# A change to a kernel

A Trainium2 kernel in raw Bass. Each change is traced through the code before it is run; then its result is given, and at the end why.

## The inputs

From the reference program:

~~~python
D_MODEL = 1024
BATCH = 1
SEQ = 1024
DEPTH = 2
GRID_W = 64
CTX_LEN = 256
HEAD_DIM = 64
ATT_WIDTH = D_MODEL // 2
ATT_HEADS = ATT_WIDTH // HEAD_DIM
LRU_WIDTH = D_MODEL // 2
LRU_BLOCKS = 8
LRU_BLOCK = LRU_WIDTH // LRU_BLOCKS
LRU_CONV = 4
LRU_PAD = (2, 1)
LRU_C = 8.0
IN_WIDTH_EVEN = 3 * ATT_WIDTH + 2 * LRU_WIDTH
WIN_ROWS_MAX = 8
WIN_COLS = 16
Q_ROWS = 2
SC_WIDTH = D_MODEL
SC_CONV = 3
SC_PAD = (1, 1)
FFN_HIDDEN = ((8 * D_MODEL + 3 * 256 - 1) // (3 * 256)) * 256
N_EVEN = (DEPTH + 1) // 2
N_ODD = DEPTH // 2
EPS = 1e-6
kernel_name = "hybrid_na_rglru_shortconv_dit"
_drawn_inputs = setup_inputs
def setup_inputs(seed: int = 0) -> dict:
    key = jax.random.key(seed)
    ks = iter(jax.random.split(key, 32))
    D = D_MODEL
    f32 = jnp.float32
    def nrm(shape, s):
        return s * jax.random.normal(next(ks), shape, f32)
    u = jax.random.uniform(next(ks), (N_EVEN, 2, LRU_WIDTH), f32, minval=0.9, maxval=0.999)
    p = u ** (1.0 / LRU_C)
    lam = jnp.log(p) - jnp.log1p(-p)
    return {
        "x": nrm((BATCH, SEQ, D), 1.0),
        "c": nrm((BATCH, D), 1.0),
        "ctx": nrm((BATCH, CTX_LEN, D), 1.0),
        "c_ctx": nrm((D,), 1.0),
        "mod_w": nrm((DEPTH, D, 6 * D), D ** -0.5),
        "mod_b": nrm((DEPTH, 6 * D), 0.02),
        "norm1_g": 1.0 + nrm((DEPTH, D), 0.05),
        "norm2_g": 1.0 + nrm((DEPTH, D), 0.05),
        "ffn_w_gu": nrm((DEPTH, D, 2 * FFN_HIDDEN), D ** -0.5),
        "ffn_w_down": nrm((DEPTH, FFN_HIDDEN, D), FFN_HIDDEN ** -0.5),
        "e_w_in": nrm((N_EVEN, D, IN_WIDTH_EVEN), D ** -0.5),
        "e_w_out": nrm((N_EVEN, ATT_WIDTH + LRU_WIDTH, D), (ATT_WIDTH + LRU_WIDTH) ** -0.5),
        "e_conv_w": nrm((N_EVEN, LRU_CONV, LRU_WIDTH), LRU_CONV ** -0.5),
        "e_conv_b": nrm((N_EVEN, LRU_WIDTH), 0.02),
        "e_lru_wr": nrm((N_EVEN, 2, LRU_BLOCKS, LRU_BLOCK, LRU_BLOCK), LRU_BLOCK ** -0.5),
        "e_lru_br": nrm((N_EVEN, 2, LRU_WIDTH), 0.02),
        "e_lru_wi": nrm((N_EVEN, 2, LRU_BLOCKS, LRU_BLOCK, LRU_BLOCK), LRU_BLOCK ** -0.5),
        "e_lru_bi": nrm((N_EVEN, 2, LRU_WIDTH), 0.02),
        "e_lru_lam": lam,
        "e_rpb": nrm((N_EVEN, ATT_HEADS, 2 * WIN_ROWS_MAX - 1, 2 * WIN_COLS - 1), 0.1),
        "o_w_in": nrm((N_ODD, D, 3 * SC_WIDTH), D ** -0.5),
        "o_conv_w": nrm((N_ODD, SC_CONV, SC_WIDTH), SC_CONV ** -0.5),
        "o_w_out": nrm((N_ODD, SC_WIDTH, D), SC_WIDTH ** -0.5),
        "final_g": 1.0 + nrm((D,), 0.05),
    }
def setup_inputs(seed=0):
    import zlib
    import numpy as np
    out = dict(_drawn_inputs(seed))
    spreads = {}
    factors = {'norm2_g': 2.744, 'e_lru_br': 8.0, 'e_lru_bi': 8.0, 'e_rpb': 8.0}
    for name, (base, spread) in spreads.items():
        noise = np.random.default_rng([zlib.crc32(name.encode()), seed]).standard_normal(out[name].shape)
        drawn = base * np.exp(spread * noise) if base else spread * noise
        out[name] = jnp.asarray(drawn.astype(out[name].dtype))
    for name, factor in factors.items():
        out[name] = (out[name] * factor).astype(out[name].dtype)
    return out
~~~

## The kernel

This version passes the check below. Parts that the changes do not touch are left out, as marked.

~~~python
from contextlib import ExitStack
import concourse.bass as bass
from concourse import mybir
ALU = mybir.AluOpType
ACT = mybir.ActivationFunctionType
AX_X = mybir.AxisListType.X
F32 = mybir.dt.float32
F32R = mybir.dt.float32r
P = 128
EPS = 1e-6
FAR = 1e30
GRID = 64
HALF = 512
UNIT = 1024
# ... lines 15 to 26 left out
def backbone(nc, t):
    x, context, out = t["x"], t["ctx"], t["out"]
    _, SEQ, D = x.shape
    CTX = context.shape[1]
    FT = D // P
    TT = SEQ // P
    CT = CTX // P
    KEYS = CTX + SEQ
    LT = t["e_conv_b"].shape[1] // P
    HID = t["ffn_w_down"].shape[1]
    ROUNDS = HID // (2 * P)
    _, HEADS, NR, NC = t["e_rpb"].shape
    MODS = 6
# ... lines 40 to 42 left out
    with es:
# ... lines 44 to 47 left out
        def at(kb, name, shape, dt=F32):
            with ExitStack() as s:
                if kb:
                    s.enter_context(nc.sbuf_tensor("below_" + name, [P, int(kb * 256)], F32))
                return s.enter_context(nc.sbuf_tensor(name, shape, dt))
        h_spill = nc.dram_tensor("h_spill", (P, FT, SEQ), F32, kind="Internal").ap()
        q_spill = nc.dram_tensor("q_spill", (LT, P, SEQ), F32, kind="Internal").ap()
        k_spill = nc.dram_tensor("k_spill", (LT, P, KEYS), F32, kind="Internal").ap()
# ... lines 56 to 59 left out
        q_raw = at(21, "q_raw", [P, SEQ])
        v_raw = at(25, "v_raw", [P, TT + CT, P])
        y_f = at(32, "y_f", [P, LT, SEQ])
        r_f = at(48, "r_f", [P, LT, SEQ])
        pt_hi0 = at(64, "pt_hi0", [P, 4, 7, P], F32R)
        pt_lo0 = at(78, "pt_lo0", [P, 4, 7, P], F32R)
        low_ctx = at(92, "low_ctx", [P, HEADS * TT])
        low_all = at(92.25, "low_all", [P, HEADS * TT])
        sums = at(92.5, "sums", [P, HEADS * TT])
        inv = at(92.75, "inv", [P, HEADS * TT])
        inv_rows = at(93, "inv_rows", [P, HALF])
        act_hi = keep("act_hi", [P, FT, SEQ], F32R)
        mod_ring = at(0, "mod_ring", [P, 4, UNIT])
        mod_row = at(16, "mod_row", [2, 2, UNIT])
        act_lo = keep("act_lo", [P, FT, SEQ], F32R)
        w_hi4 = keep("w_hi4", [P, 4, UNIT], F32R)
        w_lo4 = keep("w_lo4", [P, 4, UNIT], F32R)
        raw = keep("raw", [P, 2, UNIT])
        ident = keep("ident", [P, P])
        ones = keep("ones", [P, P])
        mod_bias = keep("mod_bias", [P, 2 * MODS, FT])
        mods = keep("mods", [P, 2 * MODS, FT])
# ... lines 82 to 93 left out
        h = at(0, "h", [P, FT, SEQ])
        w_hi2 = at(32, "w_hi2", [P, 2, UNIT], F32R)
        w_lo2 = at(40, "w_lo2", [P, 2, UNIT], F32R)
# ... lines 97 to 104 left out
        far_rows = at(96, "far_rows", [P, HEADS * NR * GRID * GRID // (4 * P)])
        rpb_neg = at(99.75, "rpb_neg", [HEADS * NR, NC])
        hid_hi = at(64, "hid_hi", [P, 2, SEQ], F32R)
        hid_lo = at(72, "hid_lo", [P, 2, SEQ], F32R)
        silu_g = at(80, "silu_g", [P, 2, HALF])
        hid_f = at(84, "hid_f", [P, 2, HALF])
        mod_in_f = at(88, "mod_in_f", [P, 2, UNIT])
        mod_acc_f = at(60, "mod_acc_f", [P, UNIT])
        z_hi = at(64, "z_hi", [P, 2, SEQ], F32R)
        z_lo = at(72, "z_lo", [P, 2, SEQ], F32R)
        cg_sb = at(80, "cg_sb", [P, 2, HALF])
        conv_t = at(84, "conv_t", [P, SEQ])
        z_f = at(88, "z_f", [P, 2, HALF])
        t_pad = at(92, "t_pad", [P, SEQ + 2])
# ... lines 119 to 124 left out
        mod_in_p = [at(kb, f"mod_in_p{j}", [P, UNIT]) for j, kb in enumerate((32, 36, 58, 62))]
        mod_acc_p = at(44, "mod_acc_p", [P, UNIT])
        g_gelu = at(40, "g_gelu", [P, SEQ])
# ... lines 128 to 133 left out
        EDGE = 14 * GRID
        MID = 10 * GRID
        MID0 = EDGE + CTX
        WIDE = MID + CTX
        assert WIDE == 896 and WIDE <= UNIT
        q_st = at(0, "q_st", [P, 2, SEQ], F32R)
        k_hi = at(8, "k_hi", [P, 2, KEYS], F32R)
        k_lo = at(18, "k_lo", [P, 2, KEYS], F32R)
        probs = [at(28 + 3.5 * j, f"probs{j}", [P, WIDE]) for j in range(3)]
        pt_hi = [pt_hi0, at(38.5, "pt_hi1", [P, 4, 7, P], F32R)]
        pt_lo = [pt_lo0, at(52.5, "pt_lo1", [P, 4, 7, P], F32R)]
        bias_t = at(66.5, "bias_t", [P, 2, MID0 + MID])
# ... lines 146 to 155 stand in the diff
        U_F0 = U_O + 2 * FT
        U_S = U_F0 + 6 * ROUNDS
        U_F1 = U_S + 4 * FT
        U_END = U_F1 + 6 * ROUNDS
        s_par, s_ident, s_turn, s_par_t = sem("par_landed"), sem("ident_made"), sem("x_turned"), sem("par_turned")
        s_cond, s_param = sem("cond_ready"), sem("par_placed")
        s_x = [sem(f"x_landed{j}") for j in range(TT + CT)]
        s_xpa, s_xpd = sem("x_placed_by_act"), sem("x_placed_by_dve")
        s_mod = [sem(f"mod_landed{j}") for j in range(4)]
        s_modmm, s_modrow, s_modt, s_modset = sem("mod_summed"), sem("mod_row_ready"), sem("mod_turned"), sem("mod_set")
        s_mu = (sem("mod_unit_landed0"), sem("mod_unit_landed1"))
        s_mp = [sem(f"mod_part_landed{j}") for j in range(4)]
        s_macc, s_mfin, s_mset = sem("mod_unit_added"), sem("mod_totals_ready"), sem("mod_vector_set")
        s_const = sem("constants_ready")
        s_raw = (sem("raw_landed0"), sem("raw_landed1"))
        s_hi, s_split = sem("unit_hi"), sem("unit_split")
# ... lines 172 to 181 left out
        s_rst, s_rin = sem("lru_stored"), sem("lru_reloaded")
        s_v, s_vev = sem("v_done"), sem("v_evacuated")
        s_ylh, s_yll = sem("lru_hi"), sem("lru_lo")
# ... lines 185 to 190 left out
        s_hraw, s_hd, s_hstep = sem("qk_landed"), sem("qk_split"), sem("qk_hi")
        s_sc, s_min, s_exp = sem("scores_done"), sem("min_ready"), sem("probs_ready")
# ... lines 193 to 195 left out
        s_pv, s_moved, s_fold = sem("pv_done"), sem("y_low_part_moved"), sem("y_folded")
        s_yf, s_yh, s_yl = sem("y_scaled"), sem("y_hi"), sem("y_lo")
# ... lines 198 to 209 left out
        NORMS = ([(h, 0, HALF, 0, mods, SH1), (h, 1, HALF, 0, mods, SH1), (ctx_t, 0, CTX, 1, mods_ctx, SH1)]
                 + [(h, a, HALF, 2, mods, SH2) for a in (0, 1)]
                 + [(h, a, HALF, 3, mods, MODS + SH1) for a in (0, 1)]
                 + [(h, a, HALF, 4, mods, MODS + SH2) for a in (0, 1)]
                 + [(h, a, HALF, None, None, None) for a in (0, 1)])
        N_X, N_CTX, N_F0, N_S, N_F1, N_END = 0, 2, 3, 5, 7, 9
        def cols(n):
            a, half, w, *_ = NORMS[n]
            return slice(half * HALF, half * HALF + w)
        SPREAD = (6, 5, 7) + (6,) * 8
        PAR = dict(n1=0, n2=16, nf=32, conv_w=40, conv_b=56, br=60, bi=68, lam=76, short_w=84, c=108)
        def window(b):
            lo = [min(max(r - 4, 0), SEQ // GRID - 8) for r in (2 * b, 2 * b + 1)]
# ... lines 223 to 225 left out
        STEPS = TT * HEADS
        BLOCKS = STEPS // 4
# ... lines 228 to 252 left out
        def used_o(j):
            return s_out, j + 1
# ... lines 255 to 264 left out
        def _(sp):
            w_in, w_out = t["e_w_in"][0], t["e_w_out"][0]
            AW = LT * P
            def load_unit(u, parity, src):
                if not isinstance(u, int) or u >= 2:
                    sp.wait_ge(s_split, u - 1)
                    if not isinstance(u, int):
                        alone(sp)
                dst = raw[:, parity, :]
                if len(src.shape) == 3:
                    dst = dst.rearrange("p (k m) -> p k m", k=src.shape[1])
                sp.dma_start(dst, src).then_inc(s_raw[parity], 16)
# ... lines 277 to 317 left out
            sp.dma_start(inner, rpb_neg[:, 7:23].rearrange("p (a k) -> p a k", a=1).to_broadcast([HEADS * NR, GRID - 15, 16])).then_inc(s_wide, 16)
# ... lines 319 to 359 left out
            def load_bias(head):
                for a in range(2):
                    for lo, r, n in ((0, 1 - a, 14), (MID0 + a * GRID, 3, 8)):
                        sp.dma_start(bias_t[64 * a:64 * a + 64, head % 2, lo:lo + n * GRID].rearrange("p (j c) -> p j c", c=GRID),
                                     rpb_wide[head, r:r + n].rearrange("j c k -> c j k")).then_inc(s_bias[head % 2], 16)
# ... lines 365 to 381 left out
            sp.wait_ge(s_hd, 1)
# ... lines 383 to 388 left out
            for j in range(LT):
                sp.dma_start(r_f[:, j, :], r_spill[j]).then_inc(s_rin, 16)
            for head in range(2, HEADS):
                if head % 2 == 0:
                    sp.wait_ge(s_vp, 2 * (head // 2))
                    load_values(head // 2)
                sp.wait_ge(s_hd, head)
                load_head(head)
                sp.wait_ge(s_min, 8 * (head - 1))
                load_bias(head)
            sp.wait_ge(s_sc, STEPS)
            sp.dma_start(h[:, 0:3, :], h_spill[:, 0:3, :]).then_inc(s_reload[0], 16)
            sp.dma_start(h[:, 3:6, :], h_spill[:, 3:6, :]).then_inc(s_reload[1], 16)
            sp.wait_ge(s_pt, STEPS)
# ... lines 403 to 433 left out
        def _(pool):
# ... lines 435 to 440 left out
            nc.gpsimd.memset(ones[:], 1.0).then_inc(s_ident, 1)
            nc.gpsimd.memset(far_rows[:], FAR).then_inc(s_far, 1)
            pool.wait_ge(s_rpb, 16)
            nc.gpsimd.tensor_scalar(rpb_neg[:], rpb_neg[:], -1.0, None, ALU.mult).then_inc(s_neg, 1)
            pool.sem_inc(s_rfree, 1)
            pool.wait_ge(s_ident, 3)
            def split(u, slot, parity, free=None):
                w_hi, w_lo = w_slot(slot)
                pool.wait_ge(s_raw[parity], 8 * u + (16 - 8 * parity))
                if free is not None:
                    pool.wait_ge(*free)
                nc.gpsimd.tensor_tensor(w_hi, raw[:, parity, :], ones[:, 0:1].to_broadcast([P, UNIT]),
                                        ALU.mult).then_inc(s_hi, 1)
                pool.wait_ge(s_hi, u + 1)
                nc.gpsimd.tensor_tensor(w_lo, raw[:, parity, :], w_hi, ALU.subtract).then_inc(s_split, 1)
            def store_lru(i):
                pool.wait_ge(s_lru, i + 2)
                nc.gpsimd.dma_start(r_spill[i], lru_q[:, 0, 0:SEQ]).then_inc(s_rst, 16)
                pool.wait_ge(s_rst, 16 * (i + 1))
                pool.sem_inc(s_rfree, 1)
            for j in range(4):
                split(j, j, j % 2)
# ... lines 463 to 467 left out
            for i in range(1, LT):
                for j in range(4):
                    split(4 * i + j, j, j % 2, used_p(i - 1, j))
                    if j == 1 and i >= 2:
                        store_lru(i - 2)
            for j in range(4):
                split(U_V + j, j, j % 2, used_p(LT - 1, j))
# ... lines 475 to 484 left out
            def high(dst, src, n):
                return nc.gpsimd.tensor_tensor(dst, src, ones[:, 0:1].to_broadcast([P, n]), ALU.mult)
            def split_head(head, part):
                slot = head % 2
                k_from, q_from = (k_raw0, q_raw0) if head < 2 else (k_raw, q_raw)
                if part == 0:
                    pool.wait_ge(s_hraw, 64 * (head + 1))
                    if head >= 2:
                        pool.wait_ge(s_sc, 8 * (head - 1))
                    high(k_hi[:, slot, :], k_from[:], KEYS).then_inc(s_hstep, 1)
                    high(q_st[:, slot, :], q_from[:], SEQ).then_inc(s_hstep, 1)
                    pool.wait_ge(s_hstep, 3 * head + 2)
                    return
                nc.gpsimd.tensor_tensor(k_lo[:, slot, :], k_from[:], k_hi[:, slot, :], ALU.subtract).then_inc(s_hstep, 1)
                pool.wait_ge(s_hstep, 3 * head + 3)
                nc.gpsimd.tensor_tensor(q_st[64:P, slot, :], q_from[64:P, :], q_st[64:P, slot, :], ALU.subtract).then_inc(s_hd, 1)
                pool.wait_ge(s_hd, head + 1)
            def split_values(pair):
                slot = pair % 2
                pool.wait_ge(s_vraw, 16 * (pair + 1))
                if pair >= 2:
                    pool.wait_ge(s_pv, 4 * (pair - 1))
                own = (slice(0, 64), slice(64, P))
                for hh in range(2):
                    steps.run(nc.gpsimd.tensor_tensor(v_st[hh][:, slot, :, own[hh]], v_raw[:, :, own[hh]],
                                                      ones[:, 0:64].rearrange("p (a c) -> p a c", a=1).to_broadcast([P, V_TILES, 64]), ALU.mult))
                for hh in range(2):
                    nc.gpsimd.tensor_tensor(v_st[hh][:, slot, :, own[1 - hh]], v_raw[:, :, own[hh]],
                                            v_st[hh][:, slot, :, own[hh]], ALU.subtract).then_inc(s_vp, 1)
                pool.wait_ge(s_vp, 2 * (pair + 1))
            def y_scaled(g):
                pool.wait_ge(s_fold, g + 1)
                pool.wait_ge(s_invr, g + 1)
                y = y_f[block_of(g)]
                nc.gpsimd.tensor_tensor(y, y, inv_rows[block_of(g)[0], :], ALU.mult).then_inc(s_yf, 1)
                pool.wait_ge(s_yf, g + 1)
            def y_low(g):
# ... lines 522 to 535 stand in the diff
            for part in range(2):
                split_head(1, part)
            split_values(0)
# ... lines 539 to 566 stand in the diff
                out_weight(j)
            for j in range(6):
                split(U_F0 + j, j, j % 2, used_o(12 + j) if j < 4 else None)
            with pool.Fori(1, ROUNDS) as i:
                for j in range(6):
                    split(6 * i + (U_F0 + j), j, j % 2, used_f(0, i - 1, j))
            for j in range(8):
                split(U_S + j, j % 4, j % 2, used_f(0, ROUNDS - 1, j) if j < 4 else used_s(0, j - 4))
            with pool.Fori(1, FT // 2) as i:
                for j in range(8):
                    split(8 * i + (U_S + j), j % 4, j % 2, used_s(i - 1, j + 4) if j < 4 else used_s(i, j - 4))
            for j in range(6):
                split(U_F1 + j, j, j % 2, used_s(FT // 2 - 1, j + 4) if j < 4 else used_f(0, ROUNDS - 1, j))
            with pool.Fori(1, ROUNDS) as i:
                for j in range(6):
                    split(6 * i + (U_F1 + j), j, j % 2, used_f(1, i - 1, j))
        @block.tensor
        def _(pe):
            def product(dst, w, x_hi, x_lo, first, last):
                w_hi, w_lo = w
                pe.matmul(dst, w_hi, x_hi, start=first, stop=False)
                pe.matmul(dst, w_lo, x_hi, start=False, stop=False)
                return pe.matmul(dst, w_hi, x_lo, start=False, stop=last)
            def columns(dst, slot, a_hi, a_lo, sl, norm=None):
                w_hi, w_lo = w_slot(slot)
                for k in range(FT):
                    if norm is not None:
                        pe.wait_ge(s_norm, 8 * norm + k + 1)
                    w = (w_hi[:, k * P:(k + 1) * P], w_lo[:, k * P:(k + 1) * P])
                    mm = product(dst, w, a_hi[:, k, sl], a_lo[:, k, sl], k == 0, k == FT - 1)
                return mm
            def norm_sum(n):
                pe.wait_ge(s_sum, 8 * (n + 1))
                for j in range(NORMS[n][2] // P):
                    mm = pe.matmul(bank[:, 7, j:j + 1], sumsq[:, j * P:(j + 1) * P], ones[:, 0:1], start=True, stop=True)
                mm.then_inc(s_ss, 1)
            def norm_spread(n):
                pe.wait_ge(s_rstd, n + 1)
                for j in range(NORMS[n][2] // P):
                    mm = pe.matmul(bank[:, SPREAD[n], j * P:(j + 1) * P], ones[:, :], diag[:, j, :], start=True, stop=True)
                mm.then_inc(s_bc, 1)
            def mod_totals(n, acc):
                pe.wait_ge(s_macc, 8 * n + 10)
                for m in range(FT):
                    mm = pe.matmul(bank[:, 7, m:m + 1], acc[:, m * P:(m + 1) * P], ones[:, 0:1], start=True, stop=True)
                mm.then_inc(s_mfin, 1)
            def out_groups(n0, group, norm=None, mod=None):
                for idx in range(16):
                    half, m = divmod(idx, FT)
                    pe.wait_ge(s_hup, n0 + idx + 1)
                    group(half, m, bank[:, 4 + m % 2, :]).then_inc(s_out, 1)
                    if mod is not None and idx == 12:
                        mod_totals(mod, mod_acc_f)
                    if norm is not None and idx == 9:
                        norm_sum(norm)
                    if norm is not None and norm != N_END and idx == 11:
                        norm_spread(norm)
                if norm is not None and norm != N_END:
                    norm_sum(norm + 1)
# ... lines 626 to 632 left out
            for tt in range(TT + CT):
# ... lines 634 to 637 left out
                for f in range(FT):
                    b = 2 * (tt % 2) + f // 4
                    mm = pe.transpose(bank[:, b, (f % 4) * P:(f % 4 + 1) * P], x_in[:, tt, f * P:(f + 1) * P], ident[:])
                    if f % 4 == 3:
                        mm.then_inc(s_turn, 1)
# ... lines 643 to 646 left out
            for u in range(2 * FT):
                c, k = divmod(u, FT)
                pe.wait_ge(s_mod[k % 4], c * 32 + 16 * (k // 4 + 1))
                for a in range(2):
                    mm = pe.matmul(bank[0:2, 2 * c + a, :], cond[:, k, :], mod_ring[:, k % 4, a * HALF:(a + 1) * HALF],
                                   start=(k == 0), stop=(k == FT - 1))
                mm.then_inc(s_modmm, 1)
# ... lines 654 to 657 left out
            for c in range(2):
# ... lines 659 to 661 left out
                for m in range(FT):
                    mm = pe.transpose(bank[:, 4, 2 * (c * FT + m):2 * (c * FT + m) + 2], mod_row[:, c, m * P:(m + 1) * P],
                                      ident[0:2, 0:2])
                mm.then_inc(s_modt, 1)
            pe.wait_ge(s_modset, 2 * 2)
            def project_in(i):
                for g, (unit, part) in enumerate(GROUPS):
                    if part == 0:
                        pe.wait_ge(s_split, 4 * i + unit + 1)
                    pe.wait_ge(s_projev, 10 * i + g + 1)
                    if part == 2:
                        mm = columns(bank[:, g % 5, 0:CTX], unit, ctx_hi, ctx_lo, slice(0, CTX), N_CTX)
                    else:
                        mm = columns(bank[:, g % 5, :], unit, act_hi, act_lo, slice(part * HALF, (part + 1) * HALF), part)
                    mm.then_inc(s_proj, 1)
# ... lines 677 to 694 left out
            for n, tt in enumerate(V_ORDER):
                if n >= 4:
                    pe.wait_ge(s_vev, n - 3)
                a_hi, a_lo, c0 = (act_hi, act_lo, tt * P) if tt < TT else (ctx_hi, ctx_lo, (tt - TT) * P)
                for k in range(FT):
                    if n == 0 and k % 2 == 0:
                        pe.wait_ge(s_split, U_V + k // 2 + 1)
                    w_hi, w_lo = w_slot(k // 2)
                    sl = slice((k % 2) * HALF, (k % 2 + 1) * HALF)
                    mm = product(bank[:, n % 4, :], (a_hi[:, k, c0:c0 + P], a_lo[:, k, c0:c0 + P]),
                                 w_hi[:, sl], w_lo[:, sl], k == 0, k == FT - 1)
                mm.then_inc(s_v, 1)
# ... lines 707 to 710 left out
            def scores(s):
                hd, b = divmod(s, TT)
                k0, wide = window(b)
                if b == 0:
                    pe.wait_ge(s_hd, hd + 1)
                if s:
                    pe.wait_ge(s_min, s)
# ... lines 718 to 722 left out
                for dst, src, n in parts:
                    out_ = bank_f[:, dst:dst + n]
                    pe.matmul(out_, q, k_hi[:, hd % 2, src:src + n], start=True, stop=False)
                    mm = pe.matmul(out_, q, k_lo[:, hd % 2, src:src + n], start=False, stop=True)
                mm.then_inc(s_sc, 1)
            def turn_probs(s):
# ... lines 729 to 734 left out
                for n in sorted(tiles):
                    mm = pe.transpose(bank[:, 2 + 2 * (s % 2) + n // 4, n % 4 * P:(n % 4 + 1) * P], p[:, tiles[n]:tiles[n] + P], ident[:])
                mm.then_inc(s_pt, 1)
            def inverse_spread(g):
# ... lines 739 to 741 left out
                for j in range(4):
                    mm = pe.transpose(bank[:, 7, j * P:(j + 1) * P], inv[:, 4 * g + j:4 * g + j + 1].to_broadcast([P, P]), ident[:])
                mm.then_inc(s_spread, 1)
            def values(g, part):
                hd, buf, every = g // 2, g % 2, spans(g % 2)
                if part == 0:
                    pe.wait_ge(s_ptl, 4 * g + 4)
                    if g % 4 == 0:
                        pe.wait_ge(s_vp, 2 * (g // 4 + 1))
                    if g:
                        pe.wait_ge(s_fold, g)
                for n in range(3 * part, min(3 * part + 3, len(every))):
                    to, tile, i0, i1 = every[n]
                    w, out_ = v_st[hd % 2][:, hd // 2 % 2, tile, :], bank[:, 6, i0 * P:i1 * P]
                    pe.matmul(out_, w, pt_hi[buf][:, i0:i1, to, :], start=n == 0, stop=False)
# ... lines 757 to 762 stand in the diff
                if j >= 5 and j % 4 == 1:
                    inverse_spread((j - 5) // 4)
                if j >= 6 and j % 4 != 1:
# ... lines 766 to 789 stand in the diff
                for q in range(4):
                    half, tile = divmod(q, 2)
                    pe.wait_ge(s_hidf, 4 * i + (q0 + q + 1))
                    for a in range(2):
                        if half == 0:
                            pe.wait_ge(s_split, 6 * i + (u0 + 2 * tile + a + 1))
                        columns(bank[:, 2 * tile + a, :], 2 * tile + a, act_hi, act_lo,
                                slice(half * HALF, (half + 1) * HALF), norm_in + half).then_inc(s_gu, 1)
                        if first and q == 0 and a == 0:
                            norm_spread(norm_in + 1)
                def down(half, m, dst):
                    if m == 0:
                        pe.wait_ge(s_split, 6 * i + (u0 + 6))
                        pe.wait_ge(s_hid, 4 * i + (q0 + 2 * half + 2))
                    sl = slice(half * HALF, (half + 1) * HALF)
                    for k in range(2):
                        w_hi, w_lo = w_slot(4 + k)
                        w = (w_hi[:, m * P:(m + 1) * P], w_lo[:, m * P:(m + 1) * P])
                        mm = product(dst, w, hid_hi[:, k, sl], hid_lo[:, k, sl], k == 0, k == 1)
                    return mm
                out_groups(16 * i + OUT_F[layer], down, norm_out, mod)
            ffn_round(0, 0, U_F0, N_F0, mod=LT, first=True)
            with pe.Fori(1, MODS) as i:
                ffn_round(0, i, U_F0, N_F0, mod=i + LT)
            with pe.Fori(MODS, ROUNDS - 1) as i:
                ffn_round(0, i, U_F0, N_F0)
            ffn_round(0, ROUNDS - 1, U_F0, N_F0, N_S)
            def short_round(i, norm_out=None, first=False):
                for tile in range(2):
                    n = 4 * i + 2 * tile
                    for g, (unit, half) in enumerate(((0, 0), (1, 0), (0, 1), (1, 1), (2, 0), (2, 1))):
                        if half == 0:
                            pe.wait_ge(s_split, 8 * i + (U_S + 3 * tile + unit + 1))
# ... lines 823 to 828 left out
                        columns(bank[:, g % 4, :], (3 * tile + unit) % 4, act_hi, act_lo,
                                slice(half * HALF, (half + 1) * HALF), N_S + half).then_inc(s_sg, 1)
                        if first and tile == 0 and g == 0:
                            norm_spread(N_S + 1)
                def down(half, m, dst):
                    if m == 0:
                        pe.wait_ge(s_split, 8 * i + (U_S + 8))
                        pe.wait_ge(s_z, 4 * i + half + 3)
                    sl = slice(half * HALF, (half + 1) * HALF)
                    for k in range(2):
                        w_hi, w_lo = w_slot(2 + k)
                        w = (w_hi[:, m * P:(m + 1) * P], w_lo[:, m * P:(m + 1) * P])
                        mm = product(dst, w, z_hi[:, k, sl], z_lo[:, k, sl], k == 0, k == 1)
                    return mm
                out_groups(16 * i + OUT_S, down, norm_out)
# ... lines 844 to 855 left out
            for tt in range(TT):
# ... lines 857 to 863 left out
                for f in range(FT):
                    b = 2 * (tt % 2) + f // 4
                    mm = pe.matmul(bank[:, b, (f % 4) * P:(f % 4 + 1) * P], h[:, f, tt * P:(tt + 1) * P], gain_diag[:, f, :],
                                   start=True, stop=True)
                    if f % 4 == 3:
                        mm.then_inc(s_fturn, 1)
# ... lines 870 to 872 left out
        def _(act):
            def square(n, f, ready=None):
                src, half, w, *_ = NORMS[n]
                if ready is not None:
# ... lines 877 to 884 left out
            def modulate(n, f):
                _, half, w, gain, shift, which = NORMS[n]
                act.wait_ge(s_scal, 8 * n + f + 1)
                dst = (ctx_hi if n == N_CTX else act_hi)[:, f, cols(n)]
                nc.scalar.activation(dst, scaled[:, (8 * n + f) % 3, 0:w], ACT.Identity, bias=shift[:, which, f:f + 1]).then_inc(s_nhi, 1)
# ... lines 890 to 915 left out
            for tt in range(TT + CT):
                dst = h[:, 0:4, tt * P:(tt + 1) * P] if tt < TT else ctx_t[:, 0:4, (tt - TT) * P:(tt - TT + 1) * P]
                act.wait_ge(s_turn, 2 * tt + 1)
                nc.scalar.copy(dst, bank[:, 2 * (tt % 2), :].rearrange("p (f c) -> p f c", c=P)).then_inc(s_xpa, 1)
# ... lines 920 to 927 left out
            for c in range(2):
                act.wait_ge(s_modmm, 4 + FT * (c + 1))
                for a in range(2):
                    nc.scalar.copy(mod_row[:, c, a * HALF:(a + 1) * HALF], bank[0:2, 2 * c + a, :]).then_inc(s_modrow, 1)
# ... lines 932 to 939 left out
            for i in range(LT):
# ... lines 941 to 943 left out
                for g, (unit, part) in enumerate(GROUPS[:8]):
                    out_of(g)
                    w = CTX if part == 2 else HALF
                    if unit == 0:
                        dst = 2 if part == 2 else CTX + 5 + part * HALF
                        nc.scalar.copy(x_pad[:, dst:dst + w], bank[:, g % 5, 0:w]).then_inc(s_projev, 1)
# ... lines 950 to 952 left out
                    o = 2 * (unit - 1) + part
                    nc.scalar.activation(qk_out[:, o, 0:w], bank[:, g % 5, 0:w], ACT.Copy,
                                         scale=-(64 ** -0.5) if unit == 1 else 1.0).then_inc(s_projev, 1)
                    act.wait_ge(s_projev, 10 * i + (5 + g + 1))
                    at0 = 0 if part == 2 else (CTX if unit == 2 else 0) + part * HALF
                    dst = (q_spill if unit == 1 else k_spill)[i, :, at0:at0 + w]
                    act.dma_start(dst, qk_out[:, o, 0:w]).then_inc(s_qk, 16)
# ... lines 960 to 982 left out
            for n, tt in enumerate(V_ORDER):
# ... lines 984 to 986 left out
                nc.scalar.copy(v_tok[:, n % 5, :], bank[:, n % 4, :]).then_inc(s_vev, 1)
                act.wait_ge(s_vev, n + 1)
                act.dma_start(v_spill[:, tt, :], v_tok[:, n % 5, :]).then_inc(s_vst[n % 5], 16)
            def exps(s):
                w = width(s) + CTX
                act.wait_ge(s_min, s + 1)
                nc.scalar.activation(probs[s % 3][:, 0:w], probs[s % 3][:, 0:w], ACT.Exp, bias=low_all[:, s:s + 1], scale=-1.0,
                                     accum_out=sums[:, s:s + 1]).then_inc(s_exp, 1)
            def turned_high(s):
# ... lines 996 to 1000 left out
                if i == 0 and g >= 2:
                    act.wait_ge(s_pv, g - 1)
                act.wait_ge(s_pt, s + 1)
                o = (2 + 2 * (s % 2)) * HALF
                nc.scalar.copy(pt_hi[g % 2][:, i, 0:n, :], bank_f[:, o:o + n * P].rearrange("p (c n) -> p c n", n=P)).then_inc(s_pth, 1)
            def inverse_rows(g):
                rows = block_of(g)[0]
                act.wait_ge(s_spread, g + 1)
                if g:
                    act.wait_ge(s_yf, g)
                nc.scalar.copy(inv_rows[rows, :], bank[rows, 7, :]).then_inc(s_invr, 1)
            def y_high(g):
                act.wait_ge(s_yf, g + 1)
                nc.scalar.copy(act_hi[block_of(g)], y_f[block_of(g)]).then_inc(s_yh, 1)
# ... lines 1015 to 1023 stand in the diff
                    low_part_moved(j // 4 - 2)
                if j >= 6 and j % 4 == 2 and j < STEPS + 6:
                    inverse_rows((j - 6) // 4)
                if j >= 11 and j % 4 == 3:
                    y_high((j - 11) // 4)
            act.wait_ge(s_const, 4)
            norm_pair(N_F0, 0)
            def ffn_round(layer, i):
                q0 = 4 * ROUNDS * layer
                for q in range(4):
                    half, tile = divmod(q, 2)
                    act.wait_ge(s_gu, 8 * i + (2 * q0 + 2 * q + 1))
# ... lines 1036 to 1038 left out
                    nc.scalar.copy(hid_hi[:, tile, half * HALF:(half + 1) * HALF], hid_f[:, q % 2, :]).then_inc(s_hidh, 1)
# ... lines 1040 to 1044 left out
            def short_round(i):
                for tile in range(2):
                    n = 4 * i + 2 * tile
                    for half in range(2):
                        act.wait_ge(s_sg, 12 * i + (6 * tile + 2 * half + 1))
                        nc.scalar.copy(cg_sb[:, half, :], bank[:, 2 * half, :]).then_inc(s_cg, 1)
                    for half in range(2):
                        act.wait_ge(s_zf, n + half + 3)
                        nc.scalar.copy(z_hi[:, tile, half * HALF:(half + 1) * HALF], z_f[:, half, :]).then_inc(s_zh, 1)
# ... lines 1054 to 1069 left out
        def _(dve):
# ... lines 1071 to 1082 left out
            def inverse_rms(n):
# ... lines 1084 to 1091 left out
                for j in range(w):
                    last = V.tensor_scalar(diag[:, j, :], ident[:], std[:, 1, j:j + 1], None, ALU.mult)
                last.then_inc(s_rstd, 1)
            def scale(n, f):
# ... lines 1096 to 1099 left out
                V.scalar_tensor_tensor(out=scaled[:, (8 * n + f) % 3, 0:w], in0=src[:, f, cols(n)], scalar=gains[:, gain, f:f + 1],
                                       in1=bank[:, SPREAD[n], 0:w], op0=ALU.mult, op1=ALU.mult).then_inc(s_scal, 1)
            def low(n, f):
                _, _, w, _, shift, which = NORMS[n]
                dve.wait_ge(s_nhi, 8 * n + f + 1)
                a_hi, a_lo = (ctx_hi, ctx_lo) if n == N_CTX else (act_hi, act_lo)
                V.scalar_tensor_tensor(out=a_lo[:, f, cols(n)], in0=scaled[:, (8 * n + f) % 3, 0:w], scalar=shift[:, which, f:f + 1],
                                       in1=a_hi[:, f, cols(n)], op0=ALU.add, op1=ALU.subtract).then_inc(s_norm, 1)
            def apply_norm(n, between=lambda f: None):
                scale(n, 0)
                scale(n, 1)
                for f in range(FT):
                    low(n, f)
                    if f + 2 < FT:
                        scale(n, f + 2)
                    between(f)
            def update(n0, idx, gate):
# ... lines 1117 to 1123 stand in the diff
                if k == 0:
                    dve.wait_ge(s_mfin, n + 1)
                    ins = V.tensor_scalar(acc[:], ring[:, 0, :], cond[:, 0, 0:1], None, ALU.mult)
                else:
                    dve.wait_ge(s_macc, 8 * n + (k + 2))
                    ins = V.scalar_tensor_tensor(out=acc[:], in0=ring[:, k % 2, :], scalar=cond[:, k, 0:1], in1=acc[:],
                                                 op0=ALU.mult, op1=ALU.add)
                ins.then_inc(s_macc, 1)
            def mod_set(n, row):
                dve.wait_ge(s_mfin, n + 2)
                V.tensor_tensor(mods[:, bass.ds(row, 1), :].rearrange("p a f -> p (a f)"), bank[:, 7, 0:FT],
                                mod_bias[:, bass.ds(row, 1), :].rearrange("p a f -> p (a f)"), ALU.add).then_inc(s_mset, 1)
            def set_gains(*sets):
                for k, src, which, g in sets:
                    last = V.scalar_tensor_tensor(out=gains[:, k, :], in0=src[:, which, :], scalar=1.0, in1=par[:, g:g + FT],
                                                  op0=ALU.add, op1=ALU.mult)
                last.then_inc(s_const, 1)
            def last_updates(n0, gate, n):
                for f in range(FT):
                    if n == N_F0 and f in (0, 3, 6):
                        dve.wait_ge(s_reload[f // 3], 16)
                    update(n0, f, gate)
# ... lines 1146 to 1148 left out
                update(n0, FT, gate)
                update(n0, FT + 1, gate)
                inverse_rms(n)
                update(n0, FT + 2, gate)
                add_squares(n + 1, 0)
                add_squares(n + 1, 1)
                def between(f):
                    if f + 3 < FT:
                        update(n0, FT + f + 3, gate)
# ... lines 1158 to 1173 left out
            for tt in range(TT + CT):
                dst = h[:, 4:8, tt * P:(tt + 1) * P] if tt < TT else ctx_t[:, 4:8, (tt - TT) * P:(tt - TT + 1) * P]
                dve.wait_ge(s_turn, 2 * tt + 2)
                V.tensor_copy(dst, bank[:, 2 * (tt % 2) + 1, :].rearrange("p (f c) -> p f c", c=P)).then_inc(s_xpd, 1)
            dve.wait_ge(s_param, 2)
            lam = par[:, PAR["lam"]:PAR["lam"] + 8]
            steps.run(V.tensor_scalar(sp_t[:, 2, :], lam, -1.0, None, ALU.mult))
            V.tensor_tensor(sp_t[:, 0, :], sp_t[:, 2, :], lam, ALU.max).then_inc(s_const, 1)
            steps.run(V.tensor_scalar(half_b[:], par[:, PAR["br"]:PAR["br"] + 16], 0.5, None, ALU.mult))
# ... lines 1183 to 1186 left out
            for c in range(2):
                dve.wait_ge(s_modt, c + 1)
                summed = bank[:, 4, 2 * c * FT:2 * (c + 1) * FT].rearrange("p (m j) -> p m j", j=2)
                for j, dst in enumerate((mods, mods_ctx)):
                    V.tensor_tensor(dst[:, c, :], summed[:, :, j], mod_bias[:, c, :], ALU.add).then_inc(s_modset, 1)
            dve.wait_ge(s_modset, 2 * 2)
            set_gains((0, mods, SC1, PAR["n1"]), (1, mods_ctx, SC1, PAR["n1"]))
# ... lines 1194 to 1200 left out
            steps.run(V.tensor_tensor(y, e, y, ALU.mult))
            steps.run(V.tensor_tensor(y2, y, y, ALU.mult))
            steps.run(V.tensor_scalar(acc, y2, 1.0 / 17, 1.0 / 15, ALU.mult, ALU.add))
            for k in (13, 11, 9, 7, 5, 3, 1):
                steps.run(V.tensor_tensor(acc, acc, y2, ALU.mult))
                steps.run(V.tensor_scalar(acc, acc, 1.0 / k, None, ALU.add))
            steps.run(V.tensor_tensor(acc, acc, y, ALU.mult))
            steps.run(V.tensor_scalar(sp_t[:, 2, :], sp_t[:, 2, :], 0.0, 2.0, ALU.max, ALU.mult))
            steps.run(V.scalar_tensor_tensor(out=sp2[:], in0=acc, scalar=4.0, in1=sp_t[:, 2, :], op0=ALU.mult, op1=ALU.add))
            V.tensor_scalar(sp4[:], sp2[:], -2.0, None, ALU.mult).then_inc(s_const, 1)
# ... lines 1211 to 1235 left out
            def recur(i):
# ... lines 1237 to 1256 left out
                V.scalar_tensor_tensor(out=lru_q[:, 0, 0:SEQ], in0=lru_i[:, 0, 0:SEQ], scalar=0.5, in1=g_gelu[:],
                                       op0=ALU.mult, op1=ALU.mult).then_inc(s_lru, 1)
# ... lines 1259 to 1271 left out
            def logits(s):
# ... lines 1273 to 1291 left out
                V.tensor_tensor_reduce(out=probs[s % 3][:, 0:w], in0=bank_f[:, 0:w], in1=bias_t[:, hd % 2, at0:at0 + w],
                                       scale=1.0, scalar=far, op0=ALU.add, op1=ALU.min,
                                       accum_out=low_all[:, s:s + 1]).then_inc(s_min, 1)
# ... lines 1295 to 1297 left out
            def turned_low(s):
# ... lines 1299 to 1302 left out
                V.tensor_tensor(pt_lo[g % 2][:, i, 0:n, :], bank_f[:, o:o + n * P].rearrange("p (c n) -> p c n", n=P),
                                pt_hi[g % 2][:, i, 0:n, :], ALU.subtract).then_inc(s_ptl, 1)
# ... lines 1305 to 1318 left out
            def hidden(layer, i, mod=None):
                q0 = 4 * ROUNDS * layer
                for q in range(4):
# ... lines 1322 to 1324 left out
                    V.tensor_tensor(hid_f[:, q % 2, :], silu_g[:, q % 2, :], bank[:, 2 * tile + 1, :], ALU.mult).then_inc(s_hidf, 1)
                    dve.wait_ge(s_hidh, 4 * i + (q0 + q + 1))
                    sl = slice(half * HALF, (half + 1) * HALF)
                    V.tensor_tensor(hid_lo[:, tile, sl], hid_f[:, q % 2, :], hid_hi[:, tile, sl], ALU.subtract).then_inc(s_hid, 1)
# ... lines 1329 to 1354 left out
            def short(i):
                for tile in range(2):
                    n, g = 4 * i + 2 * tile, 12 * i + 6 * tile
                    for half in range(2):
                        dve.wait_ge(s_cg, n + half + 1)
                        dve.wait_ge(s_sg, g + (2 * half + 2))
                        V.tensor_tensor(t_pad[:, 1 + half * HALF:1 + (half + 1) * HALF], cg_sb[:, half, :],
                                        bank[:, 2 * half + 1, :], ALU.mult).then_inc(s_t, 1)
# ... lines 1363 to 1370 left out
                    for half in range(2):
                        sl = slice(half * HALF, (half + 1) * HALF)
                        dve.wait_ge(s_sg, g + (5 + half))
                        V.tensor_tensor(z_f[:, half, :], conv_t[:, sl], bank[:, half, :], ALU.mult).then_inc(s_zf, 1)
                        dve.wait_ge(s_zh, n + half + 1)
                        V.tensor_tensor(z_lo[:, tile, sl], z_f[:, half, :], z_hi[:, tile, sl], ALU.subtract).then_inc(s_z, 1)
# ... lines 1377 to 1390 left out
            for tt in range(TT):
# ... lines 1392 to 1394 left out
                V.tensor_scalar(fin_rows[:, tt % 2, HALF:D], bank[:, 2 * (tt % 2) + 1, :], fin_scale[:, tt:tt + 1], None,
                                ALU.mult).then_inc(s_frd, 1)
# ... lines 1397 to 1413 left out
~~~

## The check

Each version is built for the chip and then run in the instruction-level simulator with its race detector on. The run must end, and the outputs must be finite and agree with the reference within bounds. A version can fail by a data race, a semaphore race, a deadlock, NaN or inf, wrong values, a read of memory that it has not written, or a refusal by the build. The simulator fills memory that was never written with NaN and refuses most reads of bytes that still belong to an earlier tile.

## Change 1, to the kernel above

~~~diff
--- before.py
+++ after.py
@@ -146,10 +146,14 @@
         v_st = [at(80.5, "v_even", [P, 2, TT + CT, P], F32R), at(90.5, "v_odd", [P, 2, TT + CT, P], F32R)]
         k_raw0 = at(85.5, "k_raw0", [P, KEYS])
         q_raw0 = at(95.5, "q_raw0", [P, SEQ])
+        o_hi = [at(81, "o_hi0", [P, UNIT], F32R), at(68, "o_hi1", [P, UNIT], F32R)]
+        o_lo0 = at(91, "o_lo0", [P, UNIT], F32R)
         bank = es.enter_context(nc.psum_tensor("bank", [P, 8, HALF], F32))
         bank_f = bank[:, :, :].rearrange("p b n -> p (b n)")
         def w_slot(s):
             return (w_hi4[:, s, :], w_lo4[:, s, :]) if s < 4 else (w_hi2[:, s - 4, :], w_lo2[:, s - 4, :])
+        def out_slot(j):
+            return (o_hi[0][:], o_lo0[:]) if j == 0 else (o_hi[1][:], w_lo4[:, 1, :]) if j == 1 else w_slot(j % 4)
         U_P = 0
         U_V = U_P + 4 * LT
         U_O = U_V + 4
@@ -522,14 +526,29 @@
                 pool.wait_ge(s_yh, g + 1)
                 nc.gpsimd.tensor_tensor(act_lo[block_of(g)], y_f[block_of(g)], act_hi[block_of(g)], ALU.subtract).then_inc(s_yl, 1)
                 pool.wait_ge(s_yl, g + 1)
-            def split_lru(j):
-                high(act_hi[:, LT + j, :], r_f[:, j, :], SEQ).then_inc(s_ylh, 1)
+            def lru_low(j):
                 pool.wait_ge(s_ylh, j + 1)
                 nc.gpsimd.tensor_tensor(act_lo[:, LT + j, :], r_f[:, j, :], act_hi[:, LT + j, :], ALU.subtract).then_inc(s_yll, 1)
                 pool.wait_ge(s_yll, j + 1)
             def out_weight(j):
-                free = (s_pv, BLOCKS - 1) if j < 3 else (s_yf, BLOCKS) if j == 3 else used_o(j - 4)
-                split(U_O + j, j % 4, j % 2, free)
+                w_hi, w_lo = out_slot(j)
+                pool.wait_ge(s_raw[j % 2], 8 * (U_O + j) + (16 - 8 * (j % 2)))
+                if j < 6:
+                    pool.wait_ge(*((s_pv, 3 * BLOCKS // 4), (s_min, STEPS - TT), (s_pv, BLOCKS - 1), (s_yf, BLOCKS),
+                                   (s_pv, BLOCKS - 1), used_o(1))[j])
+                else:
+                    pool.wait_ge(*used_o(j - 4))
+                nc.gpsimd.tensor_tensor(w_hi, raw[:, j % 2, :], ones[:, 0:1].to_broadcast([P, UNIT]),
+                                        ALU.mult).then_inc(s_hi, 1)
+                pool.wait_ge(s_hi, U_O + j + 1)
+                if j != 1:
+                    out_weight_low(j)
+            def out_weight_low(j):
+                w_hi, w_lo = out_slot(j)
+                if j == 1:
+                    pool.wait_ge(s_pv, BLOCKS - 1)
+                nc.gpsimd.tensor_tensor(w_lo, raw[:, j % 2, :], w_hi, ALU.subtract).then_inc(s_split, 1)
+                pool.wait_ge(s_split, U_O + j + 1)
             preset_bias()
             for part in range(2):
                 split_head(0, part)
@@ -539,28 +558,25 @@
             for head in range(2, HEADS):
                 y_scaled(2 * head - 4)
                 split_head(head, 0)
+                split_head(head, 1)
                 y_low(2 * head - 4)
-                split_head(head, 1)
                 y_scaled(2 * head - 3)
                 if head % 2 == 0:
                     split_values(head // 2)
-                if head == HEADS - 1:
-                    pool.wait_ge(s_rin, 16 * LT)
-                    split_lru(0)
                 y_low(2 * head - 3)
-            split_lru(1)
+            lru_low(0)
+            out_weight(0)
             y_scaled(BLOCKS - 4)
-            split_lru(2)
+            lru_low(1)
             y_low(BLOCKS - 4)
-            split_lru(3)
+            lru_low(2)
             y_scaled(BLOCKS - 3)
+            lru_low(3)
             y_low(BLOCKS - 3)
-            out_weight(0)
-            pool.wait_ge(s_split, U_O + 1)
+            out_weight(1)
             y_scaled(BLOCKS - 2)
-            out_weight(1)
-            pool.wait_ge(s_split, U_O + 2)
             y_low(BLOCKS - 2)
+            out_weight_low(1)
             y_scaled(BLOCKS - 1)
             y_low(BLOCKS - 1)
             for j in range(2, 2 * FT):
@@ -757,6 +773,18 @@
                     mm = pe.matmul(out_, w, pt_lo[buf][:, i0:i1, to, :], start=False, stop=n == len(every) - 1)
                 if part == 2:
                     mm.then_inc(s_pv, 1)
+            def project_out(half, m, dst, ks=None):
+                unit = half * FT + m
+                w_hi, w_lo = out_slot(unit)
+                pe.wait_ge(s_split, U_O + unit + 1)
+                sl = slice(half * HALF, (half + 1) * HALF)
+                order = (*range(LT, FT), *range(LT))
+                for k in order if ks is None else ks:
+                    if unit < 2 and k == 0:
+                        pe.wait_ge(s_yl, BLOCKS)
+                    w = (w_hi[:, k * P:(k + 1) * P], w_lo[:, k * P:(k + 1) * P])
+                    mm = product(dst, w, act_hi[:, k, sl], act_lo[:, k, sl], k == LT, k == LT - 1)
+                return mm
             for j in range(-2, STEPS + 5):
                 if 0 <= j < STEPS:
                     turn_probs(j)
@@ -766,24 +794,15 @@
                     values((j - 6) // 4, (j - 6) % 4)
                 if j + 2 < STEPS:
                     scores(j + 2)
-            pe.wait_ge(s_yll, LT)
-            def project_out(half, m, dst):
-                def part(m, dst, ks):
-                    unit = half * FT + m
-                    w_hi, w_lo = w_slot(unit % 4)
-                    pe.wait_ge(s_split, U_O + unit + 1)
-                    sl = slice(half * HALF, (half + 1) * HALF)
-                    for k in ks:
-                        w = (w_hi[:, k * P:(k + 1) * P], w_lo[:, k * P:(k + 1) * P])
-                        mm = product(dst, w, act_hi[:, k, sl], act_lo[:, k, sl], k == LT, k == LT - 1)
-                    return mm
-                if half == 0 and m == 0:
-                    for early in range(2):
-                        part(early, bank[:, 4 + early, :], range(LT, FT))
-                    pe.wait_ge(s_yl, BLOCKS)
-                if half or m >= 2:
-                    part(m, dst, range(LT, FT))
-                return part(m, dst, range(LT))
+                if j == STEPS:
+                    pe.wait_ge(s_yll, LT)
+                    pe.wait_ge(s_min, STEPS)
+                    project_out(0, 0, bank[:, 0, :], range(LT, FT))
+            project_out(0, 1, bank[:, 1, :], range(LT, FT))
+            def out_group(half, m, dst):
+                early = half == 0 and m < 2
+                return project_out(half, m, bank[:, m, :] if early else dst, range(LT) if early else None)
+            out_groups(0, out_group, N_F0)
             out_groups(0, project_out, N_F0)
             def ffn_round(layer, i, u0, norm_in, norm_out=None, mod=None, first=False):
                 q0 = 4 * ROUNDS * layer
@@ -1015,9 +1034,16 @@
             def low_part_moved(g):
                 act.wait_ge(s_pv, g + 1)
                 nc.scalar.copy(y_f[block_of(g)], bank[block_of(g + 2)[0], 6, :]).then_inc(s_moved, 1)
+            def lru_high(j):
+                if j == 0:
+                    act.wait_ge(s_rin, 16 * LT)
+                    act.wait_ge(s_hd, HEADS)
+                nc.scalar.copy(act_hi[:, LT + j, :], r_f[:, j, :]).then_inc(s_ylh, 1)
             for j in range(-1, STEPS + 8):
                 if j + 1 < STEPS:
                     exps(j + 1)
+                if STEPS - 7 <= j < STEPS - 3:
+                    lru_high(j - STEPS + 7)
                 if 0 <= j < STEPS:
                     turned_high(j)
                 if j >= 8 and j % 4 == 0 and j < STEPS + 8:
@@ -1117,7 +1143,8 @@
                 half, m = divmod(idx, FT)
                 dve.wait_ge(s_out, n0 + idx + 1)
                 dst = h[:, m, half * HALF:(half + 1) * HALF]
-                V.scalar_tensor_tensor(out=dst, in0=bank[:, 4 + m % 2, :], scalar=mods[:, gate, m:m + 1], in1=dst,
+                from_ = idx if isinstance(n0, int) and n0 == 0 and idx < 2 else 4 + m % 2
+                V.scalar_tensor_tensor(out=dst, in0=bank[:, from_, :], scalar=mods[:, gate, m:m + 1], in1=dst,
                                        op0=ALU.mult, op1=ALU.add).then_inc(s_hup, 1)
             def mod_unit(n, k, ring, acc):
                 dve.wait_ge(s_mu[k % 2], 64 * (n - LT) + 16 * (k // 2 + 1))
~~~

### Trace

1. The hunks in order.
   - SBUF names: `o_hi0` at 81 KiB, `o_hi1` at 68, `o_lo0` at 91, and `out_slot`.
   - Pool helpers: `split_lru` becomes `lru_low`. `out_weight` takes new slots and waits (`s_raw`, `s_pv`, `s_min`, `s_yf`, `s_out`), and `out_weight_low` is added.
   - Pool schedule around the last heads is reordered, using `s_ylh`, `s_yll`, `s_split`.
   - PE: `project_out` moves before the loop and takes `ks`.
   - PE loop: at `j == STEPS`, early products go to bank 0, then bank 1 after the loop. `out_group` and a call of `out_groups` are added before the existing call.
   - ACT: `lru_high` writes `act_hi[:, 4:8]` at four steps.
   - DVE: `update` reads bank `idx` for the first two groups with n0 = 0.

2. Space and lifetime of the new tiles. STEPS = 64 and BLOCKS = 16. `v_even` has two slots of 10*128*4 = 5 KiB, so slot 0 is 80.5 to 85.5 and `o_hi0` (81 to 85) lies inside it; `o_lo0` (91 to 95) lies inside slot 0 of `v_odd` (90.5 to 95.5). Slot 0 last holds pair 2, that is heads 4 and 5, blocks 8 to 11. The wait `(s_pv, 3 * BLOCKS // 4)` is 12, after block 11. `bias_t` has slots of 1152 + 640 = 1792 floats, 7 KiB; slot 0 is 66.5 to 73.5 and covers `o_hi1` (68 to 72). Its last user is head 6, and `(s_min, STEPS - TT)` = 56 comes after it. These closures hold.

3. Could the new Pool order deadlock? `lru_low(0)` needs `s_ylh` 1, raised by ACT at j = 57. `lru_low(3)` comes after `y_scaled(13)`, which needs `s_fold` 14. PE finishes `values(13)` at j = 60, before its `s_yll` wait at j = 64. ACT's four copies at j = 57 to 60 need `s_hd` 8 and `s_rin`, which Pool and SP give earlier. `out_weight_low(1)` needs `s_pv` 15; `values(14)` has its part 2 at j = 64, issued ahead of the `s_yll` wait in the same trip. No cycle is visible in the printed lines.

4. Bank 0 and bank 1. PE waits `s_min` 64 before writing bank 0 at j = 64, so the last logits reader has finished with the score banks. `out_group` continues in bank `m` for m < 2 with `range(LT)`, where `stop` falls at k = LT - 1. DVE reads `from_` = 0 and 1 for idx 0 and 1. The producer and the consumer agree.

5. Engines. `lru_high` is an ACT copy from SBUF to SBUF, and Pool reads only SBUF in `lru_low` and `out_weight`. The Trainium skill's PSUM page bars GpSimd from PSUM, and no new Pool operand is there.

6. The call site. The hunk ends with an added `out_groups(0, out_group, N_F0)` followed by a context line `out_groups(0, project_out, N_F0)`. Is the second call really still present? The header says 24 lines become 15. The new side has 3 context lines, 9 added lines and 3 context lines, which is 15, and the last three are `out_groups(0, project_out, N_F0)`, `def ffn_round` and `q0`. Both calls therefore run, each with 16 groups.

7. What holds the second call back? Its first wait is `s_hup` >= 1, and idx 15 asks for 16. The first call had already met 16, so none of these waits delays anything. `project_out` waits `s_split` >= U_O + unit + 1, also already met. The first call ends with `norm_sum(4)`, which waits `s_sum` 40, so the squares of norm 4 are counted before the second call starts. The suspicion that DVE might still be reading bank 4 for update 14 is probably closed by that wait, since `last_updates` adds the squares of half 1 after its updates; the unprinted lines settle the rest.

8. Weight slots in the second call. Pool continues after `out_weight(15)` with `split(U_F0 + j, j, j % 2, used_o(12 + j))` for j < 4. For j = 2 the wait is `s_out` >= 15, met near the end of the first call. It then writes `w_hi4[:, 2, :]` and `w_lo4[:, 2, :]`. In the second call, idx 2 has `out_slot(2)` = `w_slot(2)`, and PE reads the same bytes after only `s_split` >= U_O + 3. Nothing makes that Pool write precede the PE read, nor the read precede the write. The same holds for units 3 to 15, which cycle through slots 0 to 3. Here is a pair of accesses to the same SBUF with no order between them.

9. `act_hi` in the second call. In the first call, idx 11 issues `norm_spread(N_F0)`, after half 0's eight groups have read `act_hi[:, :, 0:512]`. DVE's `scale` then raises `s_scal`, and ACT's `modulate(N_F0, f)` writes `act_hi[:, f, 0:512]` after `s_scal` >= 8*3 + f + 1; DVE's `low` writes `act_lo`. The second call reads exactly these columns for idx 0 to 7 and has no wait on `s_norm`. The normalisation is released while those reads go on, so this is a second unordered pair.

10. Bank 7. `SPREAD[3]` is 7, and DVE reads `bank[:, 7, 0:512]` in `scale(N_F0, f)`. At idx 9 the second call issues `norm_sum(3)` again, writing columns 0 to 3 of bank 7 with the old `s_sum` 32 met; at idx 11 `norm_spread(3)` writes the whole bank again with the old `s_rstd` 4. Neither waits for the DVE reads. The skill's PSUM page describes TensorE write against VectorE access in one bank and quadrant as a collision, which the hardware does not arbitrate.

11. Counters afterwards. `s_out` ends at 32, not 16. `s_ss` gains two extra increments. The FFN updates' waits and some of Pool's `used_f` waits count on in `s_out` and can therefore pass early, and values would be wrong downstream. Does the surplus stop the run? Surplus increments satisfy thresholds sooner, and no printed wait requires an upper bound, so no hang is shown before the races above.

12. Weighing. The space, lifetime and early accumulation changes hold. The retained second call re-reads weight slots and `act_hi` that Pool, ACT and DVE are already free to rewrite, and it rewrites bank 7 under DVE reads. These unordered accesses follow from the wait values on every schedule and come before any wrong result reaches the output. The surplus semaphore counts and wrong values are later consequences. The forecast is a data race reported in the second output projection pass.

Verdict before the run: it fails with a data race (chance of passing: 3 in 100).

### Result

The version failed with a data race.

~~~text
RaceCondition: Single-core race (core 0)
READ(act_hi) without proper synchronization with prior op WRITE(act_hi) which is Activation instruction #435, but this READ is only synchronized with Activation instructions through #434.
Prior Instruction I-11332 : ACT Activation wait:S[scaled_ready]>=31 out=[dt.float32r@act_hi_set+6144:[[8192, 128], [1, 512]]] in=[dt.float32@scaled_set:[[1536, 128], [1, 512]], dt.float32@mods_set+30:[[96, 128], [1, 1]], 1, 0] func=ActivationFunctionType.Identity  update:S[normed_hi]++1
Current Instruction I-5368 :  PE Matmult out=[dt.float32@bank_set+2048:[[4096, 128], [1, 512]]] in=[dt.float32r@act_hi_set+6144:[[8192, 128], [1, 512]], dt.float32r@o_hi0_set+768:[[1024, 128], [1, 128]]] start_tensor_calc=False stop_tensor_calc=False tile_size=(128, 128) tile_position=(0, 0) 
~~~

## Trying a fix

Step 9 found this: scaled_ready 31 is f = 6 of norm 3, and act_hi offset 6144 is k = 6 of half 0. Output offset 2048 is bank 4, not the early bank 0, and o_hi0 marks unit 0. The reader is therefore the retained second call of step 6, which must go.

~~~diff
--- before.py
+++ after.py
@@ -804,5 +804,4 @@
                 return project_out(half, m, bank[:, m, :] if early else dst, range(LT) if early else None)
             out_groups(0, out_group, N_F0)
-            out_groups(0, project_out, N_F0)
             def ffn_round(layer, i, u0, norm_in, norm_out=None, mod=None, first=False):
                 q0 = 4 * ROUNDS * layer
~~~

With one call left, unit 0 is read only before `norm_spread(N_F0)` releases the rewrites, and `s_out` gains 16 again, as the first FFN round expects. The early sums in banks 0 and 1 are still finished by `out_group` and read by `update`. The run had already reached the second call, so the attention tail did not deadlock. What remains is a hidden fault later on, such as a load into `mod_in_f`, which overlaps `o_lo0`, in left-out lines; that seems unlikely. Chance of passing: 92 in 100.

The patched version passed the check.

The run confirms that the retained call was the fault and that no further one shows in the simulator; the patched version was not run on a chip. The patch cures it: the duplicate reads and increments are gone. It gives up no overlap and no part of the change. That the first FFN round expects 16 counts of `s_out` rests on `OUT_F`, in left-out lines. The slots, early sums and ACT copies passed together, none tested alone.

## Why change 1 failed

Engines synchronise only through semaphores, and the Trainium skill calls unsynced access to the same memory a real hazard, so the race is expected on a chip too (not run). A wait whose count was already met orders nothing that happens after that count.

Before the change, the single pass issued the eight groups of half 0 before idx 11. The rewrite of those `act_hi` columns waits for the spread made there, so every such read preceded it.

The trace in hindsight. The forecast was right. Steps 6 and 9 decided it. Step 10 is false in "`SPREAD[3]` is 7": the tuple `(6, 5, 7) + (6,) * 8` gives 6, so DVE's `scale(N_F0, f)` reads bank 6, not bank 7, and the repeated spread writes bank 6; of the two PE writes only `norm_sum` writes bank 7; whether either write meets an unordered DVE read rests on left-out lines. Step 12 repeats it in "rewrites bank 7 under DVE reads". Step 8's weight-slot pair is a real second fault that the message did not reach, and it is gone from the patched version with the call. Step 11's `used_f` effect rests on left-out lines. The passing result bears out steps 2 to 4 for the simulator.

To carry over. When a change adds a new call of a group loop, check whether the old call survives as a context line, and whether its repeated waits are already met while its operands have been released for rewriting.
